# A change to a kernel

A Trainium2 kernel in Tile. Each change is traced through the code before it is run; then its result is given, and at the end why.

## The inputs

From the reference program:

~~~python
D_MODEL = 1024
BATCH = 1
SEQ = 512
DEPTH = 2
DEC_BATCH = 1
DEC_SEQ = 256
PAST_LEN = 128
A_GROUPS = ((128, 1), (512, 4), (2048, 16))
A_HEADS = 8
A_HEAD_DIM = 64
A_WIDTH = A_HEADS * A_HEAD_DIM
A_QKV_W = len(A_GROUPS) * A_WIDTH
B_HEADS = 4
B_DK = 128
B_DV = 256
B_KW = B_HEADS * B_DK
B_VW = B_HEADS * B_DV
B_GATE_RANK = 16
B_GATE_TAU = 16.0
B_CHUNK = 64
D_FF = 4 * D_MODEL
EPS = 1e-6
NEG = -1e30
IN_SPLITS = [A_QKV_W, A_QKV_W, A_QKV_W,
             B_KW, B_KW, B_VW, B_VW,
             B_GATE_RANK, B_GATE_RANK,
             D_MODEL, D_MODEL]
IN_COLS = int(sum(IN_SPLITS))
IN_SPLIT_POINTS = [int(c) for c in np.cumsum(IN_SPLITS)[:-1]]
kernel_name = "hybrid_dilated_gla_encoder"
_drawn_inputs = setup_inputs
def setup_inputs(seed: int = 0) -> dict:
    key = jax.random.key(seed)
    ks = jax.random.split(key, 16)
    f32 = jnp.float32
    def nrm(k, shape, scale):
        return jax.random.normal(k, shape, f32) * scale
    return {
        "x_prompt": nrm(ks[0], (BATCH, SEQ, D_MODEL), 1.0),
        "x_sample": nrm(ks[1], (DEC_BATCH, DEC_SEQ, D_MODEL), 1.0),
        "norm_mix_g": 1.0 + nrm(ks[2], (DEPTH, D_MODEL), 0.02),
        "w_in": nrm(ks[3], (DEPTH, D_MODEL, IN_COLS), D_MODEL ** -0.5),
        "gla_w_gate_fwd": nrm(ks[4], (DEPTH, B_GATE_RANK, B_KW), B_GATE_RANK ** -0.5),
        "gla_b_gate_fwd": nrm(ks[5], (DEPTH, B_KW), 0.1),
        "gla_w_gate_bwd": nrm(ks[6], (DEPTH, B_GATE_RANK, B_KW), B_GATE_RANK ** -0.5),
        "gla_b_gate_bwd": nrm(ks[7], (DEPTH, B_KW), 0.1),
        "gla_norm_g": 1.0 + nrm(ks[8], (DEPTH, B_DV), 0.02),
        "w_branch_a": nrm(ks[9], (DEPTH, A_WIDTH, D_MODEL), A_WIDTH ** -0.5),
        "w_branch_b": nrm(ks[10], (DEPTH, B_VW, D_MODEL), B_VW ** -0.5),
        "w_out": nrm(ks[11], (DEPTH, D_MODEL, D_MODEL), D_MODEL ** -0.5),
        "norm_ffn_g": 1.0 + nrm(ks[12], (DEPTH, D_MODEL), 0.02),
        "w_ff1": nrm(ks[13], (DEPTH, D_MODEL, D_FF), D_MODEL ** -0.5),
        "w_ff2": nrm(ks[14], (DEPTH, D_FF, D_MODEL), D_FF ** -0.5),
        "final_norm_g": 1.0 + nrm(ks[15], (D_MODEL,), 0.02),
    }
def setup_inputs(seed=0):
    import zlib
    import numpy as np
    out = dict(_drawn_inputs(seed))
    spreads = {}
    factors = {'norm_mix_g': 2.862,
     'gla_b_gate_fwd': 3.953,
     'gla_b_gate_bwd': 4.224,
     'gla_norm_g': 6.832,
     'final_norm_g': 8.11,
     'norm_ffn_g': 8.0}
    for name, (base, spread) in spreads.items():
        noise = np.random.default_rng([zlib.crc32(name.encode()), seed]).standard_normal(out[name].shape)
        drawn = base * np.exp(spread * noise) if base else spread * noise
        out[name] = __import__('jax').numpy.asarray(drawn.astype(out[name].dtype))
    for name, factor in factors.items():
        out[name] = (out[name] * factor).astype(out[name].dtype)
    return out
~~~

## The kernel

This version passes the check below. Parts that the changes do not touch are left out, as marked.

~~~python
from contextlib import ExitStack
import numpy as np
import concourse.bass as bass
import concourse.tile as tile
from concourse import mybir
from concourse._compat import with_exitstack
F32 = mybir.dt.float32
F32R = mybir.dt.float32r
U8 = mybir.dt.uint8
AF = mybir.ActivationFunctionType
ALU = mybir.AluOpType
DM = 1024
SEQ = 512
DEC = 256
T = SEQ + DEC
DEPTH = 2
EPS = 1e-6
BIG = 1e30
NT = T // 128
NK = DM // 128
C_VA = 3072
C_QB = 4608
C_KB = 5120
C_VB = 5632
C_RB = 6656
C_GL = 7680
# ... lines 27 to 52 stand in the diff
    mats[:, 0:128] = (le - (s <= 63)) / 16
    mats[:, 128:256] = le / 16
    mats[:, 256:384] = (ge - (s >= 64)) / 16
    mats[:, 384:512] = ge / 16
    mats[:, 512:640] = (s > c) / 16.0
    mats[:, 640:768] = (s < c) / 16.0
# ... lines 59 to 65 stand in the diff
    PS = bass.MemoryType.PSUM
# ... lines 67 to 75 stand in the diff
    def b3(name, dt=F32, shape=(128, T)):
# ... lines 77 to 82 stand in the diff
        return pmx.tile(list(shape), F32, tag="pm", name=name)
    def sub(out, x, hi):
        nc.vector.tensor_tensor(out, x, hi.bitcast(F32), op=ALU.subtract)
    mats = b3("mats0", shape=(128, 512))
    mats1 = b3("mats1")
    nc.sync.dma_start(out=mats, in_=a["mats"][:, 0:512])
    nc.sync.dma_start(out=mats1, in_=a["mats"][:, 512:1280])
    cumT = cst.tile([128, 2, 256], F32R, name="cumT")
    nc.vector.tensor_copy(cumT.rearrange("p a b -> p (a b)"), mats)
    cumD = cst.tile([128, 2, 128], F32R, name="cumD")
    nc.vector.tensor_copy(cumD.rearrange("p a b -> p (a b)"), mats1[:, 0:256])
    ident = cst.tile([128, 128], F32, name="ident")
    nc.vector.tensor_copy(ident, mats1[:, 256:384])
    ones = cst.tile([128, 128], F32, name="ones")
    nc.vector.tensor_copy(ones, mats1[:, 384:512])
    mask = cst.tile([128, 256], U8, name="mask")
    nc.vector.tensor_copy(mask, mats1[:, 512:768])
    gmix = cst.tile([128, DEPTH, NK], F32, name="gmix")
    gffn = cst.tile([128, DEPTH, NK], F32, name="gffn")
# ... lines 102 to 115 stand in the diff
        c = 0
        for src, n in parts:
            nc.sync.dma_start(out=raw[:, :, c:c + n], in_=src.rearrange("(k p) c -> p k c", p=128))
            c += n
        hi = wsp.tile([128, nk, nco], F32R, tag="w", name="whi")
        lo = wsp.tile([128, nk, nco], F32R, tag="w", name="wlo")
        nc.scalar.copy(hi, raw)
        sub(lo, raw, hi)
# ... lines 124 to 164 stand in the diff
        def __init__(self):
            self.acc = {t0: b3("nacc", shape=(128, n)) for t0, n in SPLITS}
        def add(self, k, xt, t0, n):
            if k == 0:
                nc.scalar.activation(self.acc[t0], xt[:, t0:t0 + n], AF.Square)
                return
            sq = b3("sq", shape=(128, n))
            nc.scalar.activation(sq, xt[:, t0:t0 + n], AF.Square)
            nc.vector.tensor_tensor(self.acc[t0], self.acc[t0], sq, op=ALU.add)
        def rstd(self, t0, n):
            ss = pm("ss")
            nc.tensor.matmul(ss[:, :n], ones, self.acc[t0], start=True, stop=True)
            v = b3("nv", shape=(128, n))
            nc.vector.tensor_scalar(v, ss[:, :n], 1.0 / DM, EPS, op0=ALU.mult, op1=ALU.add)
            r = b3("nr", shape=(128, n))
            inv_sqrt(v, r, b3("nt", shape=(128, n)))
            return r
    def inv_sqrt(v, r, t):
        nc.scalar.activation(t, v, AF.Ln)
        nc.scalar.activation(r, t, AF.Exp, scale=-0.5)
        nc.vector.tensor_tensor(t, r, r, op=ALU.mult)
# ... lines 186 to 224 stand in the diff
                    if g == 0:
# ... lines 226 to 246 stand in the diff
        v1, v2 = b3("v1", shape=(128, NT, 128)), b3("v2", shape=(128, NT, 128))
        vd = v_dram
        for vt, t0, n in ((vsA, 0, SEQ), (vsB, SEQ, DEC)):
            nb = n // 128
            nc.sync.dma_start(out=vt[0:64, 0, :], in_=vd[t0:t0 + 64, c:c + 128])
            nc.sync.dma_start(out=vt[:, 1:nb, :],
                              in_=vd[t0 + 64:t0 + n - 64, c:c + 128].rearrange("(b p) c -> p b c", p=128))
            nc.sync.dma_start(out=vt[0:64, nb, :], in_=vd[t0 + n - 64:t0 + n, c:c + 128])
        for g, vt in ((1, v1), (2, v2)):
            cg = g * 512 + c
            nc.sync.dma_start(out=vt[:, 0:4, :], in_=vd[0:SEQ, cg:cg + 128].rearrange("(i r) c -> i r c", r=4))
            src = vd[SEQ:T, cg:cg + 128].rearrange("(i t r) c -> r i t c", t=2, r=2)
            for rr in range(2):
# ... lines 260 to 269 stand in the diff
                hi = 192 if b in (3, 5) else 256
            c0, kx = (lo, 128), (128 - lo, hi - 128)
            pt = pm("pt", (128, 2, 2, 128))
            for hh in range(2):
                pb = slice(hh * 64, hh * 64 + 64)
                if kind == 0:
                    k0 = b * 128 - 64
                    nc.tensor.matmul(sp[:, hh, lo:hi], q[0][pb, b * 128:(b + 1) * 128], k[0][pb, k0 + lo:k0 + hi],
                                     start=True, stop=True)
                else:
# ... lines 280 to 294 stand in the diff
            ptm, ptx = s1("ptm", shape=(128, 2, 128)), s1("ptx", shape=(128, 2, 128))
            nc.scalar.copy(ptm[0:kx[0]], pt[0:kx[0], 0])
            nc.vector.tensor_copy(ptx[0:kx[1]], pt[0:kx[1], 1])
            op = pm("op", (128, 2, 64))
            for hh in range(2):
                hc = slice(hh * 64, hh * 64 + 64)
                if kind == 0:
                    vs, bl = (vsA, b) if b < 4 else (vsB, b - 4)
                    vm, vx = vs[0:kx[0], bl, hc], vs[0:kx[1], bl + 1, hc]
                else:
# ... lines 305 to 321 stand in the diff
            unit(0, b)
        on = b3("on", shape=(128, NT, 128))
        sn = st("sn", (128, NT, 4))
        odn = o_dram[:, p].rearrange("(b p) c -> p b c", p=128)
        nc.sync.dma_start(out=on, in_=odn[:, :, 0:128])
        nc.sync.dma_start(out=sn, in_=odn[:, :, 128:132])
        m = st("cm", (128, NT, 2))
        nc.vector.tensor_tensor(m, s0[:, 0], sn[:, :, 0:2], op=ALU.min)
        e = st("ce", (128, 2, NT, 2))
        nc.vector.tensor_tensor(e[:, 0], m, s0[:, 0], op=ALU.subtract)
        nc.vector.tensor_tensor(e[:, 1], m, sn[:, :, 0:2], op=ALU.subtract)
# ... lines 333 to 338 left out
        for i, t in ((0, o0), (1, on)):
            nc.vector.tensor_tensor(e[:, i], e[:, i], m, op=ALU.mult)
            tv = t.rearrange("p b (h c) -> p (b h) c", h=2)
            ev = e[:, i].rearrange("p b (h o) -> p (b h) o", o=1)
            nc.vector.tensor_tensor(tv, tv, ev.to_broadcast([128, 2 * NT, 64]), op=ALU.mult)
        nc.vector.tensor_tensor(o0, o0, on, op=ALU.add)
        mt = b3("mt")
        for t0, n in SPLITS:
            tp = pm("tp")
            for j in range(n // 128):
                nc.tensor.transpose(tp[:, j * 128:(j + 1) * 128], o0[:, t0 // 128 + j, :], ident)
            nc.vector.tensor_copy(mt[:, t0:t0 + n], tp[:, :n])
# ... lines 351 to 398 stand in the diff
            for j in range(n // 128):
# ... lines 400 to 429 stand in the diff
                nc.scalar.activation(eq, cp[:, :, 0:128], AF.Exp)
                nc.scalar.activation(ek, cp[:, :, 0:128], AF.Exp, scale=-1.0)
# ... lines 432 to 439 stand in the diff
                qh, ql = s1("qh", F32R, (128, 2, 128)), s1("ql", F32R, (128, 2, 128))
                nc.scalar.copy(qh, eb)
                sub(ql, eb, qh)
# ... lines 443 to 448 stand in the diff
            ah, al = s1("ah", F32R, (128, 2, 128)), s1("al", F32R, (128, 2, 128))
            nc.scalar.copy(ah, am)
            sub(al, am, ah)
            for j in range(2):
                att[b + j] = ah[:, j, :], al[:, j, :]
        def vv(b):
# ... lines 455 to 478 stand in the diff
            op = pm("go", (128, 256))
            mm = list(passes(*att[b], *vv(b)))
            for d in range(2):
                if (d, b) in state:
                    mm += passes(*qi[d, b], *state[d, b])
            for i, (x, y) in enumerate(mm):
                nc.tensor.matmul(op, x, y, start=(i == 0), stop=(i == len(mm) - 1))
            o = s1("o")
            nc.vector.tensor_copy(o, op)
# ... lines 488 to 493 stand in the diff
        mt = [b3("mbt") for _ in range(2)]
        for b in range(0, NT, 2):
            tp = pm("tp", (128, 2, 2, 128))
            for j in range(2):
                i, jj = divmod(b + j, 3)
                o = os[b + j]
                nc.vector.scalar_tensor_tensor(o, o, r[:, b + j:b + j + 1], gt[i][:, jj, :], op0=ALU.mult, op1=ALU.mult)
                for f in range(2):
                    nc.tensor.transpose(tp[:, f, j, :], o[:, f * 128:(f + 1) * 128], ident)
            for f in range(2):
                dst = mt[f][:, b * 128:(b + 2) * 128]
# ... lines 505 to 508 left out
    xT = [b3("xT") for _ in range(NK)]
    norm = Norm()
    xin = [(a["x_prompt"].rearrange("o s d -> (o s) d"), 0, SEQ), (a["x_sample"].rearrange("o s d -> (o s) d"), SEQ, DEC)]
    for src, t0, n in xin:
        rows = []
        for j in range(n // 128):
            for half in range(2):
                t = b3("xin", shape=(128, 512))
                nc.sync.dma_start(out=t, in_=src[j * 128:(j + 1) * 128, half * 512:(half + 1) * 512])
                rows.append(t)
        for k in range(NK):
            tp = pm("tp")
            for j in range(n // 128):
# ... lines 522 to 592 stand in the diff
            nc.sync.dma_start(out=t, in_=x_dram[k * 128:(k + 1) * 128, :])
            xT.append(t)
        norm = Norm()
        def evac(k, t0, n, acc, xT=xT, norm=norm):
# ... lines 597 to 632 stand in the diff
        nc.sync.dma_start(out=gfin[i], in_=a["final_norm_g"].rearrange("(o d) -> o d", o=1)[:, i * 512:(i + 1) * 512].to_broadcast([128, 512]))
    fs = st("fs", (128, NT, 2))
    for b in range(NT):
        xs = []
        for i in range(2):
            tp = pm("tp")
            for k in range(4):
                nc.tensor.transpose(tp[:, k * 128:(k + 1) * 128], xT[4 * i + k][:, b * 128:(b + 1) * 128], ident)
            xt = b3("xt", shape=(128, 512))
            nc.vector.tensor_copy(xt, tp)
# ... lines 643 to 649 left out
        dst = (y_prompt.rearrange("o s d -> (o s) d"), b) if b < 4 else (y_sample.rearrange("o s d -> (o s) d"), b - 4)
# ... lines 651 to 656 left out
def kernel(**inputs):
# ... lines 658 to 666 left out
    y_prompt = nc.dram_tensor("y_prompt", (1, SEQ, DM), F32, kind="ExternalOutput").ap()
    y_sample = nc.dram_tensor("y_sample", (1, DEC, DM), F32, kind="ExternalOutput").ap()
# ... lines 669 to 672 left out
~~~

## The check

Each version is built for the chip and then run in the instruction-level simulator with its race detector on. The run must end, and the outputs must be finite and agree with the reference within bounds. A version can fail by a data race, a semaphore race, a deadlock, NaN or inf, wrong values, a read of memory that it has not written, or a refusal by the build. The simulator fills memory that was never written with NaN and refuses most reads of bytes that still belong to an earlier tile. Tile gives a tile its slot at its first write; tiles of one tag take their slots in the order in which the code first writes them, while other ready work may be reordered; a deadlock over slots is found when the kernel is built.

## Change 1, to the kernel above

~~~diff
--- before.py
+++ after.py
@@ -27,26 +27,28 @@
 C_GA = 7712
 C_GB = 8736
 SPLITS = ((0, SEQ), (SEQ, DEC))
-VW = 1536 + 32
-VSL = VW // 4
+V_SLICES = tuple((i * 264, min(264, 1568 - i * 264)) for i in range(6))
+SLOPES = np.exp2(np.float32(-8.0) * np.arange(1, 25, dtype=np.float32) / np.float32(24)).astype(np.float32)
 def shape_constants():
     p = np.arange(128)
     f32 = np.float32
-    slopes = np.exp2(f32(-8.0) * np.arange(1, 25, dtype=f32) / f32(24)).astype(f32)
-    def bias(dist, ok, slope):
-        return np.where(ok, slope * dist.astype(f32), f32(BIG)).astype(f32)
-    out = np.empty((4, 128, 2, 3, 256), f32)
+    def bias(dist, ok):
+        return np.where(ok, dist, BIG).astype(f32)
     d0 = np.abs(np.arange(256)[None, :] - 64 - p[:, None])
     dp = np.abs(p[None, :] - p[:, None])
     same = (p[None, :] % 4) == (p[:, None] % 4)
     half = (p[None, :] // 64) == (p[:, None] // 64)
+    ratio = 2.0 ** (-8 / 3)
+    out = np.empty((128, 3, 256), f32)
+    out[:, 0] = bias(d0, d0 <= 64)
+    out[:, 1, :128] = bias(4 * dp, dp <= 64)
+    out[:, 1, 128:] = bias(4 * dp * ratio, same)
+    out[:, 2, :128] = bias(4 * dp, half)
+    out[:, 2, 128:] = bias(4 * dp * ratio, half & same)
+    qs = np.empty((128, 4, 2), f32)
     for h in range(8):
-        o = out[h // 2, :, h % 2]
-        o[:, 0] = bias(d0, d0 <= 64, slopes[h])
-        o[:, 1, :128] = bias(4 * dp, dp <= 64, slopes[8 + h])
-        o[:, 1, 128:] = bias(4 * dp, same, slopes[16 + h])
-        o[:, 2, :128] = bias(4 * dp, half, slopes[8 + h])
-        o[:, 2, 128:] = bias(4 * dp, half & same, slopes[16 + h])
+        for g in range(2):
+            qs[h % 2 * 64:h % 2 * 64 + 64, h // 2, g] = -0.125 / SLOPES[g * 8 + h]
     s, c = p[:, None], p[None, :]
     le, ge = (s <= c).astype(f32), (s >= c).astype(f32)
     mats = np.zeros((128, 1280), f32)
@@ -59,7 +61,7 @@
     mats[:, 768:896] = np.eye(128)
     mats[:, 896:1024] = 1.0
     mats[:, 1024:1152] = mats[:, 1152:1280] = s > c
-    return {"alibi": out, "mats": mats}
+    return {"alibi": out, "qscale": qs, "mats": mats}
 @with_exitstack
 def encoder(ctx: ExitStack, tc: tile.TileContext, a, y_prompt, y_sample):
     nc = tc.nc
@@ -67,9 +69,10 @@
     cst = ctx.enter_context(tc.tile_pool(name="cst", bufs=1))
     big = ctx.enter_context(tc.tile_pool(name="big", bufs=37))
     wraw = ctx.enter_context(tc.tile_pool(name="wraw", bufs=2))
-    wsp = ctx.enter_context(tc.tile_pool(name="wsp", bufs=8))
-    stp = ctx.enter_context(tc.tile_pool(name="stp", bufs=4))
+    wsp = ctx.enter_context(tc.tile_pool(name="wsp", bufs=6))
+    stp = ctx.enter_context(tc.tile_pool(name="stp", bufs=2))
     pac = ctx.enter_context(tc.tile_pool(name="pac", bufs=3, space=PS))
+    oht = ctx.enter_context(tc.tile_pool(name="oht", bufs=4))
     pmx = ctx.enter_context(tc.tile_pool(name="pmx", bufs=5, space=PS))
     drm = ctx.enter_context(tc.tile_pool(name="drm", bufs=1, space=bass.MemoryType.DRAM))
     scope = {}
@@ -77,6 +80,8 @@
         return big.tile(list(shape), dt, tag="b3", name=name)
     def s1(name, dt=F32, shape=(128, 256)):
         return scope["s1"].tile(list(shape), dt, tag="s1", name=name)
+    def k2(name, dt):
+        return scope["k2"].tile([128, 2, 256], dt, tag="k2", name=name)
     def st(name, shape):
         return stp.tile(list(shape), F32, tag=name, name=name)
     def pm(name, shape=(128, 512)):
@@ -102,14 +107,17 @@
     for l in range(DEPTH):
         nc.sync.dma_start(out=gmix[:, l, :], in_=a["norm_mix_g"][l].rearrange("(k p) -> p k", p=128))
         nc.sync.dma_start(out=gffn[:, l, :], in_=a["norm_ffn_g"][l].rearrange("(k p) -> p k", p=128))
-    glT = cst.tile([33, T], F32, name="glT")
-    nc.vector.memset(glT[32:33, :], 1.0)
-    wgate = cst.tile([33, 4, 256], F32, name="wgate")
-    nc.vector.memset(wgate, 0.0)
+    qsc = cst.tile([128, 4, 2], F32, name="qsc")
+    nc.sync.dma_start(out=qsc, in_=a["qscale"])
+    dist = cst.tile([128, 3, 256], F32, name="dist")
+    nc.sync.dma_start(out=dist, in_=a["alibi"])
+    glT = cst.tile([98, T], F32R, name="glT")
+    wgate = cst.tile([98, 1024], F32R, name="wgate")
     v_dram = drm.tile([T, 1536], F32, name="v_dram")
     o_dram = drm.tile([T, 4, 132], F32, name="o_dram")
     x_dram = drm.tile([DM, T], F32, name="x_dram")
     ma_dram = drm.tile([512, T], F32, name="ma_dram")
+    la_dram = drm.tile([T, 1024], F32, name="la_dram")
     mb_dram = drm.tile([DM, T], F32, name="mb_dram")
     def wunit(parts, nk, nco):
         raw = wraw.tile([128, nk, nco], F32, tag="raw", name="raw")
@@ -124,41 +132,47 @@
         return hi, lo
     def passes(hi, lo, xh, xl):
         return ((hi, xh), (hi, xl), (lo, xh))
-    def feat_units(w, c0, nkt):
-        return [wunit([(w[k * 128:(k + 4) * 128, c0:c0 + 256], 256)], 4, 256) for k in range(0, nkt, 4)]
-    def feat_mm(units, ci, x, t0, n):
+    def feat_mm(unit, ci, x, t0, n):
+        hi, lo = unit
         acc = pac.tile([128, 512], F32, tag="acc", name="acc")
-        nkt = 4 * len(units)
+        nkt = len(x)
         for k in range(nkt):
-            hi, lo = units[k // 4]
             xh, xl = x[k]
             for j, (wt, xt) in enumerate(passes(hi, lo, xh, xl)):
                 nc.tensor.matmul(
-                    acc[:, :n], wt[:, k % 4, ci * 128:(ci + 1) * 128], xt[:, t0:t0 + n],
+                    acc[:, :n], wt[:, k, ci * 128:(ci + 1) * 128], xt[:, t0:t0 + n],
                     start=(k == 0 and j == 0), stop=(k == nkt - 1 and j == 2))
         return acc
-    def feat_dense(w, c0, x, evac, ncol=256):
-        units = feat_units(w, c0, len(x))
-        for ci in range(ncol // 128):
+    def feat_units(w, c0, ncol, nkt):
+        step = 1024 // nkt
+        return [(c0 + u * step, wunit([(w[:nkt * 128, c0 + u * step:c0 + (u + 1) * step], step)], nkt, step))
+                for u in range(ncol // step)]
+    def feat_dense(w, c0, x, evac, ncol=128, stagger=0, between=None):
+        nkt = len(x)
+        per = 8 // nkt
+        tiles = ncol // 128
+        head = tiles - stagger
+        for i in range(0, head, per):
+            (_, u), = feat_units(w, c0 + i * 128, per * 128, nkt)
+            for ci in range(per):
+                for t0, n in SPLITS:
+                    evac(i + ci, t0, n, feat_mm(u, ci, x, t0, n))
+        if stagger:
+            units = [u for _, u in feat_units(w, c0 + head * 128, stagger * 128, nkt)]
             for t0, n in SPLITS:
-                evac(ci, t0, n, feat_mm(units, ci, x, t0, n))
-    def feat_dense_staggered(w, x, evac):
-        for g in range(3):
-            feat_dense(w, g * 256, x, lambda ci, t0, n, acc, g=g: evac(2 * g + ci, t0, n, acc))
-        units = feat_units(w, 768, len(x))
-        for t0, n in SPLITS:
-            for ci in range(2):
-                evac(6 + ci, t0, n, feat_mm(units, ci, x, t0, n))
+                for i, u in enumerate(units):
+                    evac(head + i, t0, n, feat_mm(u, 0, x, t0, n))
+                between(t0, n)
     def tok_dense(parts_of, nco, x, evac):
-        units = [wunit(parts_of(u), 2, nco) for u in range(4)]
+        units = [wunit(parts_of(u), 4, nco) for u in range(2)]
         for b in range(NT):
             acc = pac.tile([128, 512], F32, tag="acc", name="acc")
             for k in range(NK):
-                hi, lo = units[k // 2]
+                hi, lo = units[k // 4]
                 xh, xl = x[k]
                 for j, (wt, xt) in enumerate(passes(hi, lo, xh, xl)):
                     nc.tensor.matmul(
-                        acc[:, :nco], xt[:, b * 128:(b + 1) * 128], wt[:, k % 2, :],
+                        acc[:, :nco], xt[:, b * 128:(b + 1) * 128], wt[:, k % 4, :],
                         start=(k == 0 and j == 0), stop=(k == NK - 1 and j == 2))
             evac(b, acc)
     class Norm:
@@ -186,39 +200,38 @@
         nc.vector.tensor_tensor(t, t, v, op=ALU.mult)
         nc.vector.tensor_scalar(t, t, -0.5, 1.5, op0=ALU.mult, op1=ALU.add)
         nc.vector.tensor_tensor(r, r, t, op=ALU.mult)
-    def normed(xT, norm, g):
-        h = [(b3("hh", F32R), b3("hl", F32R)) for _ in range(NK)]
-        for t0, n in SPLITS:
+    class Normed:
+        def __init__(self):
+            self.h = [(b3("hh", F32R), b3("hl", F32R)) for _ in range(NK)]
+        def part(self, xT, norm, g, t0, n):
             r = norm.rstd(t0, n)
             for k in range(NK):
                 t = b3("ht", shape=(128, n))
                 nc.vector.scalar_tensor_tensor(t, xT[k][:, t0:t0 + n], g[:, k:k + 1], r, op0=ALU.mult, op1=ALU.mult)
-                nc.scalar.copy(h[k][0][:, t0:t0 + n], t)
-                sub(h[k][1][:, t0:t0 + n], t, h[k][0][:, t0:t0 + n])
-        return h
-    def split_from(dram, k):
-        x = b3("spl")
+                hh, hl = (x[:, t0:t0 + n] for x in self.h[k])
+                nc.scalar.copy(hh, t)
+                sub(hl, t, hh)
+    def split_from(dram, k, alloc):
+        x = alloc("spl", F32)
         nc.sync.dma_start(out=x, in_=dram[k * 128:(k + 1) * 128, :])
-        hi, lo = b3("sph", F32R), b3("spl2", F32R)
+        hi, lo = alloc("sph", F32R), alloc("spl2", F32R)
         nc.scalar.copy(hi, x)
         sub(lo, x, hi)
         return hi, lo
-    def by_class(ap, lo, n):
-        return ap.rearrange("p (i r) -> p r i", r=4)
     def put_classes(put, dst, acc, t0, n):
         if t0 == 0:
             put(dst[:, :SEQ].rearrange("p (r i) -> p r i", r=4), acc[:, :n].rearrange("p (i r) -> p r i", r=4))
         else:
             put(dst[:, SEQ:].rearrange("p (r i) -> p r i", r=4), acc[:, :n].rearrange("p (i r) -> p r i", r=4))
-    def attention_pair(p, w_in, h, later):
+    def attention_pair(p, w_in, h):
         q, k = [], []
         for g in range(3):
             for which, lst in ((0, q), (1, k)):
                 dst = b3("qk")
                 lst.append(dst)
-                def put(o, i, which=which):
+                def put(o, i, which=which, g=g):
                     if which == 0:
-                        nc.vector.tensor_scalar(o, i, -0.125, None, op0=ALU.mult)
+                        nc.vector.tensor_scalar(o, i, qsc[:, p, min(g, 1):min(g, 1) + 1], None, op0=ALU.mult)
                     else:
                         nc.scalar.copy(o, i)
                 def evac(ci, t0, n, acc, g=g, dst=dst, put=put):
@@ -226,21 +239,7 @@
                         put(dst[:, t0:t0 + n], acc[:, :n])
                     else:
                         put_classes(put, dst, acc, t0, n)
-                c0 = which * 1536 + g * 512 + p * 128
-                units = [wunit([(w_in[:, c0:c0 + 128], 128)], 8, 128)]
-                for t0, n in SPLITS:
-                    acc = pac.tile([128, 512], F32, tag="acc", name="acc")
-                    hi, lo = units[0]
-                    for kk in range(NK):
-                        xh, xl = h[kk]
-                        for j, (wt, xt) in enumerate(passes(hi, lo, xh, xl)):
-                            nc.tensor.matmul(
-                                acc[:, :n], wt[:, kk, :], xt[:, t0:t0 + n],
-                                start=(kk == 0 and j == 0), stop=(kk == NK - 1 and j == 2))
-                    evac(0, t0, n, acc)
-        bias = [b3("bias", shape=(128, 3, 256)) for _ in range(2)]
-        for hh in range(2):
-            nc.sync.dma_start(out=bias[hh], in_=a["alibi"][p, :, hh])
+                feat_dense(w_in, which * 1536 + g * 512 + p * 128, h, evac)
         c = p * 128
         vsA = b3("vsA", shape=(128, 5, 128))
         vsB = b3("vsB", shape=(128, 3, 128))
@@ -260,10 +259,9 @@
                 nc.sync.dma_start(out=vt[rr * 64:(rr + 1) * 64, 4:6, :], in_=src[rr])
         o0 = b3("o0", shape=(128, NT, 128))
         s0 = st("s0", (128, 2, NT, 2))
-        o12 = b3("o12", shape=(128, NT, 128))
-        s12 = st("s12", (128, NT, 4))
         def unit(kind, b):
             sp = pm("sp", (128, 2, 256))
+            oh = oht.tile([128, 132], F32, tag="oh", name="oh") if kind else None
             lo, hi = 0, 256
             if kind == 0:
                 lo = 64 if b in (0, 4) else 0
@@ -280,15 +278,16 @@
                     for g in (1, 2):
                         nc.tensor.matmul(sp[:, hh, (g - 1) * 128:g * 128], q[g][pb, b * 128:(b + 1) * 128],
                                          k[g][pb, b * 128:(b + 1) * 128], start=True, stop=True)
-                bt = bias[hh][:, 0 if kind == 0 else (1 if b < 4 else 2), :]
+                bt = dist[:, 0 if kind == 0 else (1 if b < 4 else 2), :]
+                slope = float(SLOPES[(0 if kind == 0 else 8) + 2 * p + hh])
                 if kind == 0:
                     nm, ls = s0[:, 0, b, hh:hh + 1], s0[:, 1, b, hh:hh + 1]
                 else:
-                    nm, ls = s12[:, b, hh:hh + 1], s12[:, b, 2 + hh:3 + hh]
+                    nm, ls = oh[:, 128 + hh:129 + hh], oh[:, 130 + hh:131 + hh]
                 t = s1("t")
                 nc.vector.tensor_tensor_reduce(out=t[:, lo:hi], in0=sp[:, hh, lo:hi], in1=bt[:, lo:hi], op0=ALU.add,
-                                               op1=ALU.min, scale=1.0, scalar=3e38, accum_out=nm)
-                pr = s1("pr")
+                                               op1=ALU.min, scale=slope, scalar=3e38, accum_out=nm)
+                pr = t
                 nc.scalar.activation(pr[:, lo:hi], t[:, lo:hi], AF.Exp, bias=nm, scale=-1.0, accum_out=ls)
                 for g in range(2):
                     nc.tensor.transpose(pt[0:kx[g], g, hh, :], pr[:, c0[g]:c0[g] + kx[g]], ident)
@@ -305,17 +304,14 @@
                     vm, vx = v1[:, b, hc], v2[:, b, hc]
                 nc.tensor.matmul(op[:, hh, :], ptm[0:kx[0], hh, :], vm, start=True, stop=False)
                 nc.tensor.matmul(op[:, hh, :], ptx[0:kx[1], hh, :], vx, start=False, stop=True)
-            dst = o0 if kind == 0 else o12
-            nc.vector.tensor_copy(dst[:, b, :], op.rearrange("p a b -> p (a b)"))
+            nc.vector.tensor_copy(oh[:, 0:128] if kind else o0[:, b, :], op.rearrange("p a b -> p (a b)"))
             if kind == 1:
                 if b < 4:
-                    rows = [(slice(0, 128), o_dram[0:SEQ, p].rearrange("(i r) c -> r i c", r=4)[b])]
+                    nc.sync.dma_start(out=o_dram[0:SEQ, p].rearrange("(i r) c -> r i c", r=4)[b], in_=oh)
                 else:
                     od = o_dram[SEQ:T, p].rearrange("(i r) c -> r i c", r=4)
-                    rows = [(slice(rr * 64, rr * 64 + 64), od[2 * (b - 4) + rr]) for rr in range(2)]
-                for ps, od in rows:
-                    nc.sync.dma_start(out=od[:, 0:128], in_=o12[ps, b, :])
-                    nc.sync.dma_start(out=od[:, 128:132], in_=s12[ps, b, :])
+                    for rr in range(2):
+                        nc.sync.dma_start(out=od[2 * (b - 4) + rr], in_=oh[rr * 64:rr * 64 + 64, :])
         for b in range(NT):
             unit(1, b)
         for b in range(NT):
@@ -351,48 +347,28 @@
         nc.sync.dma_start(out=ma_dram[p * 128:(p + 1) * 128, :], in_=mt)
     def gla_head(hd, w_in, h, gn):
         qt, kt = b3("gq"), b3("gk")
-        units = [wunit([(w_in[k * 128:(k + 4) * 128, C_QB + hd * 128:C_QB + (hd + 1) * 128], 128),
-                        (w_in[k * 128:(k + 4) * 128, C_KB + hd * 128:C_KB + (hd + 1) * 128], 128)], 4, 256)
-                 for k in (0, 4)]
-        for ci in range(2):
-            for t0, n in SPLITS:
-                acc = feat_mm(units, ci, h, t0, n)
-                if ci == 0:
-                    nc.vector.tensor_scalar(qt[:, t0:t0 + n], acc[:, :n], 128.0 ** -0.5, None, op0=ALU.mult)
+        for c0, dst in ((C_QB, qt), (C_KB, kt)):
+            def evac(ci, t0, n, acc, c0=c0, dst=dst):
+                if c0 == C_QB:
+                    nc.vector.tensor_scalar(dst[:, t0:t0 + n], acc[:, :n], 128.0 ** -0.5, None, op0=ALU.mult)
                 else:
-                    nc.scalar.copy(kt[:, t0:t0 + n], acc[:, :n])
+                    nc.scalar.copy(dst[:, t0:t0 + n], acc[:, :n])
+            feat_dense(w_in, c0 + hd * 128, h, evac)
         vh = [b3("vh", F32R, (128, 3, 256)) for _ in range(2)]
         vl = [b3("vl", F32R, (128, 3, 256)) for _ in range(2)]
         gt = [b3("gt", F32, (128, 3, 256)) for _ in range(2)]
-        def evac(b, acc):
+        def evac_v(b, acc):
             i, j = divmod(b, 3)
             nc.scalar.copy(vh[i][:, j, :], acc[:, 0:256])
             sub(vl[i][:, j, :], acc[:, 0:256], vh[i][:, j, :])
+        def evac_r(b, acc):
+            i, j = divmod(b, 3)
             th = s1("th")
-            nc.scalar.activation(th, acc[:, 256:512], AF.Tanh, scale=0.5)
-            nc.vector.scalar_tensor_tensor(th, th, 1.0, acc[:, 256:512], op0=ALU.add, op1=ALU.mult)
+            nc.scalar.activation(th, acc[:, 0:256], AF.Tanh, scale=0.5)
+            nc.vector.scalar_tensor_tensor(th, th, 1.0, acc[:, 0:256], op0=ALU.add, op1=ALU.mult)
             nc.vector.tensor_tensor(gt[i][:, j, :], th, gn, op=ALU.mult)
-        tok_dense(lambda u: [(w_in[u * 256:(u + 1) * 256, C_VB + hd * 256:C_VB + (hd + 1) * 256], 256),
-                             (w_in[u * 256:(u + 1) * 256, C_RB + hd * 256:C_RB + (hd + 1) * 256], 256)], 512, h, evac)
-        lah = [b3("lah", F32R, (128, 3, 256)) for _ in range(2)]
-        lal = [b3("lal", F32R, (128, 3, 256)) for _ in range(2)]
-        for b in range(0, NT, 2):
-            z = pm("z", (128, 2, 256))
-            for j in range(2):
-                nc.tensor.matmul(z[:, j, :], glT[:, (b + j) * 128:(b + j + 1) * 128], wgate[:, hd, :],
-                                 start=True, stop=True)
-            for j in range(2):
-                i, jj = divmod(b + j, 3)
-                e = s1("le")
-                nc.scalar.activation(e, z[:, j, :], AF.Abs)
-                nc.scalar.activation(e, e, AF.Exp, scale=-1.0)
-                nc.scalar.activation(e, e, AF.Ln, bias=1.0)
-                nc.vector.scalar_tensor_tensor(e, z[:, j, :], 0.0, e, op0=ALU.min, op1=ALU.subtract)
-                nc.scalar.copy(lah[i][:, jj, :], e)
-                sub(lal[i][:, jj, :], e, lah[i][:, jj, :])
-        def la(b, d):
-            i, j = divmod(b, 3)
-            return lah[i][:, j, d * 128:(d + 1) * 128], lal[i][:, j, d * 128:(d + 1) * 128]
+        for c0, evac in ((C_VB, evac_v), (C_RB, evac_r)):
+            tok_dense(lambda u: [(w_in[u * 512:(u + 1) * 512, c0 + hd * 256:c0 + (hd + 1) * 256], 256)], 256, h, evac)
         ktok = b3("ktok", shape=(128, NT, 128))
         for t0, n in SPLITS:
             tp = pm("tp")
@@ -400,30 +376,23 @@
                 nc.tensor.transpose(tp[:, j * 128:(j + 1) * 128], kt[:, t0 + j * 128:t0 + (j + 1) * 128], ident)
             nc.scalar.copy(ktok[:, t0 // 128:(t0 + n) // 128, :], tp[:, :n].rearrange("p (b c) -> p b c", c=128))
         need_kd = ((0, 1, 2, 4), (1, 2, 3, 5))
-        kdh, kdl = {}, {}
-        for d in range(2):
-            dp = pm("dp", (128, 4, 128))
-            for i, b in enumerate(need_kd[d]):
-                for j, x in enumerate(la(b, d)):
-                    nc.tensor.matmul(dp[:, i, :], cumD[:, d, :], x, start=(j == 0), stop=(j == 1))
-            kd = b3("kd", shape=(128, 4, 128))
-            nc.scalar.activation(kd, dp, AF.Exp)
-            h4, l4 = b3("kdh", F32R, (128, 4, 128)), b3("kdl", F32R, (128, 4, 128))
-            b0 = need_kd[d][0]
-            nc.vector.tensor_tensor(kd[:, 0:3], kd[:, 0:3], ktok[:, b0:b0 + 3], op=ALU.mult)
-            nc.vector.tensor_tensor(kd[:, 3], kd[:, 3], ktok[:, need_kd[d][3]], op=ALU.mult)
-            nc.scalar.copy(h4, kd)
-            sub(l4, kd, h4)
-            for i, b in enumerate(need_kd[d]):
-                kdh[d, b], kdl[d, b] = h4[:, i, :], l4[:, i, :]
-        qi, att, dec = {}, {}, st("dec", (128, 2, NT))
+        kdh, kdl, qi, att, dec = {}, {}, {}, {}, st("dec", (128, 2, NT))
         for b in range(0, NT, 2):
+            lraw = k2("lraw", F32)
+            nc.sync.dma_start(out=lraw, in_=la_dram[b * 128:(b + 2) * 128, hd * 256:(hd + 1) * 256]
+                              .rearrange("(j p) c -> p j c", p=128))
+            lh, ll = k2("lh", F32R), k2("ll", F32R)
+            nc.scalar.copy(lh, lraw)
+            sub(ll, lraw, lh)
+            qv = qt[:, b * 128:(b + 2) * 128].rearrange("p (j c) -> p j c", j=2)
+            kv = kt[:, b * 128:(b + 2) * 128].rearrange("p (j c) -> p j c", j=2)
             ap = [pm("ap", (128, 2, 128)) for _ in range(2)]
             for d in range(2):
+                dc = slice(d * 128, (d + 1) * 128)
                 cp = pm("cp", (128, 2, 256))
                 for j in range(2):
-                    for i, x in enumerate(la(b + j, d)):
-                        nc.tensor.matmul(cp[:, j, :], x, cumT[:, d, :], start=(i == 0), stop=(i == 1))
+                    for i, x in enumerate((lh, ll)):
+                        nc.tensor.matmul(cp[:, j, :], x[:, j, dc], cumT[:, d, :], start=(i == 0), stop=(i == 1))
                 eq = s1("eq", shape=(128, 2, 128))
                 eb = s1("eb", shape=(128, 2, 128))
                 ek = s1("ek", shape=(128, 2, 128))
@@ -432,8 +401,6 @@
                 nc.scalar.activation(eb, cp[:, :, 128:256], AF.Exp)
                 last = 127 if d == 0 else 0
                 nc.vector.tensor_copy(dec[:, d, b:b + 2], eb[:, :, last])
-                qv = qt[:, b * 128:(b + 2) * 128].rearrange("p (j c) -> p j c", j=2)
-                kv = kt[:, b * 128:(b + 2) * 128].rearrange("p (j c) -> p j c", j=2)
                 nc.vector.tensor_tensor(eq, eq, qv, op=ALU.mult)
                 nc.vector.tensor_tensor(ek, ek, kv, op=ALU.mult)
                 nc.vector.tensor_tensor(eb, eb, qv, op=ALU.mult)
@@ -443,6 +410,19 @@
                 for j in range(2):
                     qi[d, b + j] = qh[:, j, :], ql[:, j, :]
                     nc.tensor.matmul(ap[d][:, j, :], ek[:, j, :], eq[:, j, :], start=True, stop=True)
+                js = [j for j in range(2) if b + j in need_kd[d]]
+                sj = slice(js[0], js[-1] + 1)
+                dp = pm("dp", (128, 2, 128))
+                for i, x in enumerate((lh, ll)):
+                    nc.tensor.matmul(dp[:, sj, :], cumD[:, d, :], x[:, sj, dc], start=(i == 0), stop=(i == 1))
+                kd = s1("kd", shape=(128, 2, 128))
+                nc.scalar.activation(kd[:, sj], dp[:, sj], AF.Exp)
+                nc.vector.tensor_tensor(kd[:, sj], kd[:, sj], ktok[:, b + sj.start:b + sj.stop, :], op=ALU.mult)
+                kh, kl = s1("kdh", F32R, (128, 2, 128)), s1("kdl", F32R, (128, 2, 128))
+                nc.scalar.copy(kh[:, sj], kd[:, sj])
+                sub(kl[:, sj], kd[:, sj], kh[:, sj])
+                for j in js:
+                    kdh[d, b + j], kdl[d, b + j] = kh[:, j, :], kl[:, j, :]
             am = s1("am", shape=(128, 2, 128))
             nc.scalar.copy(am, ap[0])
             nc.vector.copy_predicated(am, mask.rearrange("p (j c) -> p j c", j=2), ap[1])
@@ -455,24 +435,25 @@
             i, j = divmod(b, 3)
             return vh[i][:, j, :], vl[i][:, j, :]
         state = {}
-        for d, chains in ((0, ((0, 1, 2, 3), (4, 5))), (1, ((3, 2, 1, 0), (5, 4)))):
-            for chain in chains:
-                prev = None
-                for b, nxt in zip(chain[:-1], chain[1:]):
-                    up = pm("up", (128, 256))
-                    v_h, v_l = vv(b)
-                    for i, (x, y) in enumerate(passes(kdh[d, b], kdl[d, b], v_h, v_l)):
-                        nc.tensor.matmul(up, x, y, start=(i == 0), stop=(i == 2))
-                    sn = s1("sn")
-                    if prev is None:
-                        nc.vector.tensor_copy(sn, up)
-                    else:
-                        nc.vector.scalar_tensor_tensor(sn, prev, dec[:, d, b:b + 1], up, op0=ALU.mult, op1=ALU.add)
-                    prev = sn
-                    sh, sl = s1("sh", F32R), s1("sl", F32R)
-                    nc.scalar.copy(sh, sn)
-                    sub(sl, sn, sh)
-                    state[d, nxt] = sh, sl
+        def carry(d, b, nxt, prev):
+            up = pm("up", (128, 256))
+            v_h, v_l = vv(b)
+            for i, (x, y) in enumerate(passes(kdh[d, b], kdl[d, b], v_h, v_l)):
+                nc.tensor.matmul(up, x, y, start=(i == 0), stop=(i == 2))
+            sn = s1("sn")
+            if prev is None:
+                nc.vector.tensor_copy(sn, up)
+            else:
+                nc.vector.scalar_tensor_tensor(sn, prev, dec[:, d, b:b + 1], up, op0=ALU.mult, op1=ALU.add)
+            sh, sl = s1("sh", F32R), s1("sl", F32R)
+            nc.scalar.copy(sh, sn)
+            sub(sl, sn, sh)
+            state[d, nxt] = sh, sl
+            return sn
+        for chain in ((3, 2, 1, 0), (5, 4)):
+            prev = None
+            for b, nxt in zip(chain[:-1], chain[1:]):
+                prev = carry(1, b, nxt, prev)
         ssum = st("ssum", (128, NT))
         os = []
         for b in range(NT):
@@ -488,6 +469,8 @@
             sq = s1("osq")
             nc.scalar.activation(sq, o, AF.Square, accum_out=ssum[:, b:b + 1])
             os.append(o)
+            if b not in (3, 5):
+                fwd = carry(0, b, b + 1, None if b in (0, 4) else fwd)
         r, t = st("grs", (128, NT)), st("grt", (128, NT))
         nc.vector.tensor_scalar(ssum, ssum, 1.0 / 256, EPS, op0=ALU.mult, op1=ALU.add)
         inv_sqrt(ssum, r, t)
@@ -522,71 +505,99 @@
                 nc.tensor.transpose(tp[:, j * 128:(j + 1) * 128], rows[2 * j + k // 4][:, (k % 4) * 128:(k % 4 + 1) * 128], ident)
             nc.vector.tensor_copy(xT[k][:, t0:t0 + n], tp[:, :n])
             norm.add(k, xT[k], t0, n)
-    gfin = None
+    nh = Normed()
+    for t0, n in SPLITS:
+        nh.part(xT, norm, gmix[:, 0, :], t0, n)
     for l in range(DEPTH):
         w_in = a["w_in"][l]
         mixers = ExitStack()
-        scope["s1"] = mixers.enter_context(tc.tile_pool(name=f"sml{l}", bufs=36))
+        scope["s1"] = mixers.enter_context(tc.tile_pool(name=f"sml{l}", bufs=38))
+        scope["k2"] = mixers.enter_context(tc.tile_pool(name=f"smk{l}", bufs=3))
         for k in range(NK):
             nc.sync.dma_start(out=x_dram[k * 128:(k + 1) * 128, :], in_=xT[k])
-        h = normed(xT, norm, gmix[:, l, :])
-        for sl in range(4):
-            def parts(u, sl=sl):
-                rows = slice(u * 256, (u + 1) * 256)
-                c0 = C_VA + sl * VSL
-                if sl < 3:
-                    return [(w_in[rows, c0:c0 + VSL], VSL)]
-                return [(w_in[rows, c0:C_QB], VSL - 32), (w_in[rows, C_GL:C_GL + 32], 32)]
-            def evac(b, acc, sl=sl):
-                t = b3("vst", shape=(128, VSL))
-                nc.scalar.copy(t, acc[:, :VSL]) if b % 2 else nc.vector.tensor_copy(t, acc[:, :VSL])
-                n = VSL if sl < 3 else VSL - 32
-                nc.sync.dma_start(out=v_dram[b * 128:(b + 1) * 128, sl * VSL:sl * VSL + n], in_=t[:, :n])
-                if sl == 3:
-                    tp = pm("tp")
-                    nc.tensor.transpose(tp[0:32, 0:128], t[:, n:], ident)
-                    nc.vector.tensor_copy(glT[0:32, b * 128:(b + 1) * 128], tp[0:32, 0:128])
-            tok_dense(parts, VSL, h, evac)
+        h = nh.h
+        raw = wraw.tile([98, 4, 256], F32, tag="raw", name="graw")
+        nc.vector.memset(raw, 0.0)
         for i, (w, bs) in enumerate((("gla_w_gate_fwd", "gla_b_gate_fwd"), ("gla_w_gate_bwd", "gla_b_gate_bwd"))):
             cs = slice(i * 128, (i + 1) * 128)
-            nc.sync.dma_start(out=wgate[i * 16:(i + 1) * 16, :, cs], in_=a[w][l].rearrange("r (h c) -> r h c", h=4))
-            nc.sync.dma_start(out=wgate[32:33, :, cs], in_=a[bs][l:l + 1].rearrange("o (h c) -> o h c", h=4))
+            for r0 in (0, 32, 64):
+                nc.sync.dma_start(out=raw[r0 + i * 16:r0 + (i + 1) * 16, :, cs], in_=a[w][l].rearrange("r (h c) -> r h c", h=4))
+            for r0 in (96, 97):
+                nc.sync.dma_start(out=raw[r0:r0 + 1, :, cs], in_=a[bs][l:l + 1].rearrange("o (h c) -> o h c", h=4))
+        rawf = raw.rearrange("p h c -> p (h c)")
+        nc.scalar.copy(wgate, rawf)
+        sub(wgate[64:97, :], rawf[64:97, :], wgate[64:97, :])
+        for c0, nco in V_SLICES:
+            nv = min(nco, 1536 - c0)
+            def parts(u, c0=c0, nco=nco, nv=nv):
+                rows = slice(u * 512, (u + 1) * 512)
+                out = [(w_in[rows, C_VA + c0:C_VA + c0 + nv], nv)]
+                return out + ([(w_in[rows, C_GL:C_GL + 32], 32)] if nv < nco else [])
+            def evac(b, acc, c0=c0, nco=nco, nv=nv):
+                t = s1("vst")if nco <= 256 else b3("vst", shape=(128, 264))
+                nc.scalar.copy(t[:, :nv], acc[:, :nv]) if b % 2 else nc.vector.tensor_copy(t[:, :nv], acc[:, :nv])
+                nc.sync.dma_start(out=v_dram[b * 128:(b + 1) * 128, c0:c0 + nv], in_=t[:, :nv])
+                if nv == nco:
+                    return
+                gx = s1("gx", F32R, (128, 128))
+                gl = acc[:, nv:nco]
+                nc.scalar.copy(gx[:, 0:32], gl)
+                sub(gx[:, 32:64], gl, gx[:, 0:32])
+                nc.vector.tensor_copy(gx[:, 64:96], gx[:, 0:32].bitcast(F32))
+                nc.vector.tensor_copy(gx[:, 96:98], ones[:, 0:2])
+                tp = pm("tp")
+                nc.tensor.transpose(tp[0:98, 0:128], gx[:, 0:98].bitcast(F32), ident)
+                nc.vector.tensor_copy(glT[:, b * 128:(b + 1) * 128], tp[0:98, 0:128])
+            tok_dense(parts, nco, h, evac)
+        for b in range(NT):
+            for i in range(2):
+                z = pm("z")
+                nc.tensor.matmul(z, glT[:, b * 128:(b + 1) * 128], wgate[:, i * 512:(i + 1) * 512], start=True, stop=True)
+                e = k2("le", F32).rearrange("p a c -> p (a c)")
+                nc.scalar.activation(e, z, AF.Abs)
+                nc.scalar.activation(e, e, AF.Exp, scale=-1.0)
+                nc.scalar.activation(e, e, AF.Ln, bias=1.0)
+                nc.vector.scalar_tensor_tensor(e, z, 0.0, e, op0=ALU.min, op1=ALU.subtract)
+                nc.sync.dma_start(out=la_dram[b * 128:(b + 1) * 128, i * 512:(i + 1) * 512], in_=e)
         gn = cst.tile([128, 256], F32, tag="gn", name="gn")
         nc.sync.dma_start(out=gn, in_=a["gla_norm_g"][l:l + 1, :].to_broadcast([128, 256]))
         nc.vector.tensor_scalar(gn, gn, 0.5, None, op0=ALU.mult)
         for p in range(4):
-            attention_pair(p, w_in, h, None)
+            attention_pair(p, w_in, h)
         for hd in range(4):
             gla_head(hd, w_in, h, gn)
-        xa = [split_from(ma_dram, k) for k in range(4)]
-        ta = [None] * NK
-        for g in range(4):
-            sg = [b3("sga") for _ in range(2)]
-            feat_dense(w_in, C_GA + g * 256, h, lambda ci, t0, n, acc, sg=sg: nc.scalar.activation(
-                sg[ci][:, t0:t0 + n], acc[:, :n], AF.Tanh, scale=0.5))
-            def evac(ci, t0, n, acc, g=g, sg=sg):
-                s = sg[ci][:, t0:t0 + n]
-                nc.vector.scalar_tensor_tensor(s, s, 1.0, acc[:, :n], op0=ALU.add, op1=ALU.mult)
-                ta[2 * g + ci] = sg[ci]
-            feat_dense(a["w_branch_a"][l], g * 256, xa, evac)
-        sgb = [b3("sgb") for _ in range(NK)]
-        for g in range(4):
-            feat_dense(w_in, C_GB + g * 256, h, lambda ci, t0, n, acc, g=g: nc.scalar.activation(
-                sgb[2 * g + ci][:, t0:t0 + n], acc[:, :n], AF.Tanh, scale=0.5))
-        xb = [split_from(mb_dram, k) for k in range(NK)]
-        mg = [None] * NK
-        for g in range(4):
-            def evac(ci, t0, n, acc, g=g):
-                k = 2 * g + ci
-                s = sgb[k][:, t0:t0 + n]
-                nc.vector.scalar_tensor_tensor(s, s, 1.0, acc[:, :n], op0=ALU.add, op1=ALU.mult)
-                nc.vector.tensor_tensor(s, s, ta[k][:, t0:t0 + n], op=ALU.add)
-                if mg[k] is None:
-                    mg[k] = b3("mgh", F32R), b3("mgl", F32R)
-                mh, ml = mg[k]
-                nc.scalar.copy(mh[:, t0:t0 + n], s)
-                sub(ml[:, t0:t0 + n], s, mh[:, t0:t0 + n])
-            feat_dense(a["w_branch_b"][l], g * 256, xb, evac)
+        mixers.close()
+        ffn = ExitStack()
+        ffp = ffn.enter_context(tc.tile_pool(name=f"ffp{l}", bufs=14))
+        def f3(name, dt):
+            return ffp.tile([128, T], dt, tag="f3", name=name)
+        xa = [split_from(ma_dram, k, b3) for k in range(4)]
+        ta = []
+        for k in range(NK):
+            ta.append(b3("sga"))
+            feat_dense(w_in, C_GA + k * 128, h, lambda ci, t0, n, acc, s=ta[k]: nc.scalar.activation(
+                s[:, t0:t0 + n], acc[:, :n], AF.Tanh, scale=0.5))
+        def evac(k, t0, n, acc):
+            s = ta[k][:, t0:t0 + n]
+            nc.vector.scalar_tensor_tensor(s, s, 1.0, acc[:, :n], op0=ALU.add, op1=ALU.mult)
+        feat_dense(a["w_branch_a"][l], 0, xa, evac, ncol=DM)
+        xb = [split_from(mb_dram, k, f3) for k in range(NK)]
+        sgb = []
+        for k in range(NK):
+            sgb.append(b3("sgb"))
+            feat_dense(w_in, C_GB + k * 128, h, lambda ci, t0, n, acc, s=sgb[k]: nc.scalar.activation(
+                s[:, t0:t0 + n], acc[:, :n], AF.Tanh, scale=0.5))
+        mg = []
+        def evac(k, t0, n, acc):
+            s = sgb[k][:, t0:t0 + n]
+            nc.vector.scalar_tensor_tensor(s, s, 1.0, acc[:, :n], op0=ALU.add, op1=ALU.mult)
+            nc.vector.tensor_tensor(s, s, ta[k][:, t0:t0 + n], op=ALU.add)
+            if len(mg) <= k:
+                mg.append((b3("mgh", F32R), b3("mgl", F32R)))
+            mh, ml = mg[k]
+            nc.scalar.copy(mh[:, t0:t0 + n], s)
+            sub(ml[:, t0:t0 + n], s, mh[:, t0:t0 + n])
+        feat_dense(a["w_branch_b"][l], 0, xb, evac, ncol=DM)
         xT = []
         for k in range(NK):
             t = b3("xT")
@@ -597,36 +608,35 @@
             x = xT[k][:, t0:t0 + n]
             nc.vector.scalar_tensor_tensor(x, acc[:, :n], 0.5, x, op0=ALU.mult, op1=ALU.add)
             norm.add(k, xT[k], t0, n)
-        feat_dense_staggered(a["w_out"][l], mg, evac)
-        mixers.close()
-        ffn = ExitStack()
-        ffp = ffn.enter_context(tc.tile_pool(name=f"ffp{l}", bufs=12))
-        h = normed(xT, norm, gffn[:, l, :])
+        fh = Normed()
+        feat_dense(a["w_out"][l], 0, mg, evac, ncol=DM, stagger=3,
+                   between=lambda t0, n: fh.part(xT, norm, gffn[:, l, :], t0, n))
+        h = fh.h
         last = l == DEPTH - 1
         norm = None if last else Norm()
         for c in range(4):
             hid = []
-            for g in range(4):
-                hid += [(b3("hih", F32R), ffp.tile([128, T], F32R, tag="hil", name="hil")) for _ in range(2)]
-                def evac(ci, t0, n, acc, g=g, hid=hid):
-                    hh, hl = hid[2 * g + ci]
+            for k in range(8):
+                hid.append((b3("hih", F32R), f3("hil", F32R)))
+                def evac(ci, t0, n, acc, hh=hid[k][0], hl=hid[k][1]):
                     r = b3("rl", shape=(128, n))
                     nc.scalar.activation(r, acc[:, :n], AF.Relu)
                     nc.vector.tensor_tensor(r, r, acc[:, :n], op=ALU.mult)
                     nc.scalar.copy(hh[:, t0:t0 + n], r)
                     sub(hl[:, t0:t0 + n], r, hh[:, t0:t0 + n])
-                feat_dense(a["w_ff1"][l], c * 1024 + g * 256, h, evac)
+                feat_dense(a["w_ff1"][l], c * 1024 + k * 128, h, evac)
             def evac2(k, t0, n, acc, xT=xT, c=c, norm=norm):
                 x = xT[k][:, t0:t0 + n]
                 nc.vector.tensor_tensor(x, x, acc[:, :n], op=ALU.add)
                 if c == 3 and norm is not None:
                     norm.add(k, xT[k], t0, n)
             w2 = a["w_ff2"][l][c * 1024:(c + 1) * 1024, :]
-            if c == 3:
-                feat_dense_staggered(w2, hid, evac2)
+            if c == 3 and not last:
+                nh = Normed()
+                feat_dense(w2, 0, hid, evac2, ncol=DM, stagger=3,
+                           between=lambda t0, n: nh.part(xT, norm, gmix[:, l + 1, :], t0, n))
             else:
-                for g in range(4):
-                    feat_dense(w2, g * 256, hid, lambda ci, t0, n, acc, g=g, e=evac2: e(2 * g + ci, t0, n, acc))
+                feat_dense(w2, 0, hid, evac2, ncol=DM)
         ffn.close()
     gfin = [b3("gfin", shape=(128, 512)) for _ in range(2)]
     for i in range(2):
~~~

### Trace

1. The hunks, in the order of the diff.
   - Constants: `alibi` becomes unscaled distances [128,3,256], `qscale` [128,4,2] is new, and `V_SLICES` replaces `VSL`.
   - Pools: `wsp` 8→6, `stp` 4→2, new `oht` of 4; helper `k2`.
   - `cst`: `qsc`, `dist`, `glT` and `wgate` as 98-row F32R; new `la_dram`.
   - `feat_dense`, `feat_units` and `tok_dense` rewritten, with `stagger` and `between`; `Normed` replaces `normed`; `split_from` takes `alloc`.
   - Attention: scaled q, shared `dist`, `oh` tiles in place of `o12`/`s12`.
   - GLA: `la` through DRAM, `kd` made per pair, `carry` interleaved with the outputs.
   - Layer body: `sml` 38, `smk` 3, the gate, `mixers.close()` moved up, `ffp` 12→14 and shared by `xb` and `hil`, staggered `w_out` and `w_ff2`.

2. Constants and attention. Is the bias still right? q carries -0.125/slope, `in1=bt` is the distance, and `scale=slope` with `op0=ALU.add` gives -score + slope·distance. For group 2, `4 * dp * ratio` times `SLOPES[8+h]` is `SLOPES[16+h]`, since eight steps are 2^(-8/3). Masked cells stay finite (1e30 times at least 2^-5.4). `pr = t` is an in-place elementwise activation. This holds if `scale` multiplies the result of op0, which the Trainium skill does not say.

3. `oh` tiles. `unit(1, b)` writes columns 128:132 through the two accumulators and 0:128 through the copy, then DMAs the whole tile out. All 132 columns are written; 4 slots rotate and each is freed by its DMA. Closed.

4. V slices. i=0..4 give width 264; i=5 gives c0=1320, nco=248, nv=216, leaving 32 gate columns. 216+1320=1536. The [128,256] `vst` holds 248. `raw` becomes 4·264·4=4224 bytes.

5. Gate operands. `gx` writes 0:32 hi, 32:64 lo, 64:96 hi, 96:98 ones, so the transposed 98 rows are all written. `wgate` rows 0:64 hold hi, 64:96 lo, 96 the bias lo, 97 the bias hi. The product is hi·hi + lo·hi + hi·lo + bias. The subtract starts at partition 64 on every operand, so one quadrant. `raw` is zeroed before the DMAs. Column order h·256+d·128 matches `hd * 256` and `dc`. Closed.

6. GLA PSUM. `dp[:, sj, :]` is one group of two matmuls and only `sj` is read. `ap[d]` and `cp` open their second group after the first has stopped, so a `first_mm` clearing the bank's bits, as the Trainium skill's PSUM page describes, hurts no open sum. Live `pm` tiles: ap0, ap1, cp, dp, within 5.

7. Does `s1` with 38 slots jam? Per pair the tiles kept are qh, ql, kh, kl for two d, plus ah, al: 10, so 30 after three pairs. Backward carry 3→2 adds sn, sh, sl: 33. Carry 2→1 reaches 36, then frees kh, kl of the middle pair and the old sn: 33. Carry 1→0 peaks at 36 and falls to 32; 5→4 peaks at 35 and ends at 32. The output loop adds o and three forward tiles while releasing state[1,0] and later att and qi, and stays below 38. `k2` with 3: lraw, lh, ll fit, and lraw is freed by `sub`. Closed.

8. Space in the mixer phase, per partition: `cst` 15776; `big` 37·3072=113664; `wraw` 8448; `wsp` 25344; `oht` 4·544=2176; `sml` 38912; `smk` 6144. Sum 210464. `stp`, from the printed tags, is about 576·2=1152, giving 211616 against about 208 KiB. The tags in the left-out lines are small; this is close but fits on the printed lines. With `ffp` in place of the mixers the total is 2048 less.

9. `w_out` staggered: xT 8 + mg 16 + fh 16 exceeds 37 `b3` slots. Does `between(0, 512)` block? Some `fh` tiles must wait for `mg`. `mg` is released after the three t0=512 accumulations, whose accs take the three `pac` slots freed by the t0=0 evacuations. Those matmuls need no new `b3` tile, so they finish and release `mg`. `wsp` 6 holds three hi/lo units. Closed.

10. `w_ff2` staggered, c=3: xT 8 + hih 8 + nh 16 + nacc 1 = 33, plus r, nv, nt, ht, at most 37. Closed.

11. The `f3` tag. `ffp` is `bufs=14`, and `f3` gives every tile `tag="f3"`. The new line is `xb = [split_from(mb_dram, k, f3) for k in range(NK)]`, with NK = 1024 // 128 = 8. Each call makes `x` and then `hi, lo = alloc("sph", F32R), alloc("spl2", F32R)`. Who frees them? `x` goes after `sub(lo, x, hi)`. hi and lo are read by `feat_dense(a["w_branch_b"][l], 0, xb, evac, ncol=DM)`, where every output tile runs `for k in range(nkt)` with nkt = 8, so none is released before the eighth output tile.

12. Slots by hand. k=0: x, hi, lo take 3, x is freed, 2 remain. k=1: 4 remain. k=3: 8. k=5: 12. k=6: x takes the 13th and hi the 14th; lo needs a 15th. x cannot go, since its last reader is the `sub` that writes lo. The other 13 (six pairs and this hi) wait for the `w_branch_b` matmuls, the first of which needs `x[6]` and `x[7]`. Even without x, 16 kept tiles exceed 14.

13. Could anything else free a slot? The pool is opened fresh in this layer, `hil` is first written only in the later ff1 loop, and no other printed line uses `f3` before. `ffn.close()` comes at the end of the layer. Reordering ready work does not help, because the cycle consists of data needs. In the old code these tiles were `b3`: sgb 8, ta 8, xb 16 plus one, within 37.

14. Weighing. The `f3` shortage is certain on every schedule and shows in layer 0, when slots are allocated at build. The space sum is tight but fits, and the meaning of `scale` would matter only in a run. The forecast is a deadlock over slots in `ffp0`, found by the build at the low half of `xb[6]`.

Verdict before the run: it deadlocks (chance of passing: 3 in 100).

### Result

The version deadlocked.

~~~text
DeadlockException: Deadlock detected!
Tile spl2_8972 (needed by I-8974, InstTensorTensor from kernel.py::90) is waiting for a slot of tag 'f3' of pool 'ffp0' (bufs=14); all of that tag's slots are held by sph_8935, sph_8941, sph_8947, sph_8953, sph_8959, sph_8965, sph_8971, spl2_8936, spl2_8942, spl2_8948, spl2_8954, spl2_8960, spl2_8966, spl_8969.
Tile whi_9653 (needed by I-9655, InstTensorCopy from kernel.py::130) is waiting for a slot of tag 'w' of pool 'wsp' (bufs=6); all of that tag's slots are held by whi_9455, whi_9521, whi_9587, wlo_9456, wlo_9522, wlo_9588.
Tile raw_9783 (needed by I-9784, InstDMACopy from kernel.py::126) is waiting for a slot of tag 'raw' (without tag= or offset=, a tile's tag is its name) of pool 'wraw' (bufs=2); all of that tag's slots are held by raw_9651, raw_9717.
Tile acc_9556 (needed by I-9557, InstMatmult from kernel.py::142) is waiting for a slot of tag 'acc' (without tag= or offset=, a tile's tag is its name) of pool 'pac' (bufs=3); all of that tag's slots are held by acc_9459, acc_9490, acc_9525.
If the tiles on a line above must be live at the same time, raise bufs= for their tag or give some of them another tag.
  line 679, in kernel: with tile.TileContext(nc) as tc:
~~~

## Trying a fix

Steps 11 and 12 found it: the message's first line has `spl2_8972`, the low half of `xb[6]`, waiting for `f3` in `ffp0` (bufs=14). Holders are seven `sph`, six `spl2` and `spl_8969`. Raising `bufs` to 17 would exceed step 8's space; `b3` has room for two pairs.

~~~diff
--- before.py
+++ after.py
@@ -582,5 +582,5 @@
             nc.vector.scalar_tensor_tensor(s, s, 1.0, acc[:, :n], op0=ALU.add, op1=ALU.mult)
         feat_dense(a["w_branch_a"][l], 0, xa, evac, ncol=DM)
-        xb = [split_from(mb_dram, k, f3) for k in range(NK)]
+        xb = [split_from(mb_dram, k, f3 if k < 6 else b3) for k in range(NK)]
         sgb = []
         for k in range(NK):
~~~

Six pairs peak at 13 of 14 `f3` slots, with the raw tile of k=5. In `b3`, h 16, ta 8, the two pairs 4 and sgb 8 make 36; once h is freed, mg 16 makes 36 again, within 37. No pool grows. Remaining risks are the meaning of `scale` in the reduce and the staggered `w_out`, which this deadlock hid; both look sound. Chance of passing: 83 in 100.

The patched version passed the check.

The patched version passed, so its slots suffice; it was not run on a chip. The try's second sum of 36 is too high. Each `mg` pair is made in the `evac` that reads `ta[k]` and `sgb[k]` for the last time, so 16 `mg` tiles never stand beside all of `ta` and `sgb`. The patch cures the fault: the pairs of k=6 and k=7 get `b3` slots. It gives up part of the move of `xb` to `ffp`. Giving all eight pairs `b3` as before the change would undo the whole move, and would not do at this line: h 16, ta 8 and xb 16 make 40, over 37. The `xb` line would also have to go back behind the `sgb` products, the last readers of `h`. The one edited line is what the run tested.

## Why change 1 failed

The rule is in the message: tiles that must live at the same time need that many slots in their tag. Every output tile of the `w_branch_b` product sums over all eight pairs, so their hi and lo tiles live together until the last of these tiles, and no reordering can release one earlier. Before the change they were `b3` tiles, in a tag of 37 slots that held them beside `ta` and `sgb`, since they were made after the last use of `h`.

On a chip. The build stops while the instructions are being ordered, so no program exists and nothing reaches a chip.

The trace in hindsight. The forecast was right. Steps 11 and 12 decided it.

Step 12 has false words. It says of the `w_branch_b` matmuls "the first of which needs `x[6]` and `x[7]`"; the first matmul reads `x[0]`, and it is the first accumulated sum that needs all eight. The finding stands.

The pass of the patched version, which keeps those lines, settles the doubts of steps 2 and 8 for the check: the order of `scale` and op0, and the space sum, which rested partly on left-out tags. The slot findings of steps 7, 9 and 10 also hold in it.

To carry over. When a change moves tiles to a smaller pool under one shared tag, count every tile that must live until the same consumer, plus any other tile of that tag still live at that point, temporaries included, against `bufs`, stopping at the first tile that exceeds it.
